# A change to a kernel

A Trainium2 kernel in raw Bass. Each change is traced through the code before it is run; then its result is given, and at the end why.

## The inputs

From the reference program:

~~~python
D_MODEL = 1024
BATCH = 1
SEQ = 512
DEPTH = 2
HEAD_DIM = 64
N_TOK_HEADS = 12
N_KV_HEADS = 3
GQA_GROUP = N_TOK_HEADS // N_KV_HEADS
N_MEM_HEADS = 4
N_MEM = 256
Q_W = N_TOK_HEADS * HEAD_DIM
KV_W = N_KV_HEADS * HEAD_DIM
QM_W = N_MEM_HEADS * HEAD_DIM
IN_W = Q_W + 2 * KV_W + QM_W
MIX_WIDTH = Q_W + QM_W
D_FF = -(-8 * D_MODEL // (3 * 256)) * 256
N_MIXERS = 3
BLOCK = 128
A_RADIUS = 128
C_GROUPS = ((128, 1), (512, 4), (2048, 16))
ROPE_THETA = 500000.0
ROPE_DIMS = HEAD_DIM // 4
AXIAL_THETA = 10000.0
GRID_W = 64
EPS = 1e-6
N_A = (DEPTH + 2) // N_MIXERS
N_B = (DEPTH + 1) // N_MIXERS
ATTN_SCALE = HEAD_DIM ** -0.5
DEPTH_2 = 1
RW_HEADS = 8
RW_HEAD_DIM = 64
RW_DIM = RW_HEADS * RW_HEAD_DIM
W_LORA = 64
A_LORA = 64
G_LORA = 128
GN_EPS = 64e-5
MLA_HEADS = 8
QK_NOPE = 64
QK_ROPE = 32
V_HEAD = 64
Q_LORA = 384
KV_LORA = 256
ROPE_THETA_2 = 10000.0
Q_BLOCK = 128
N_GROUPS = 4
EXPERTS_PER_GROUP = 8
N_EXPERTS = N_GROUPS * EXPERTS_PER_GROUP
TOP_K = 2
D_EXPERT = 256
def setup_inputs(seed=0):
    out = dict(first_inputs(seed))
    for name, value in second_inputs(seed + 1).items():
        if name != "x":
            out[name + "_2"] = value
    return out
def setup_inputs(seed=0):
    import zlib
    import numpy as np
    out = dict(_drawn_inputs(seed))
    spreads = {}
    factors = {'mem_norm_g': 2.865,
     'attn_sink': 8.0,
     'qk_norm_g': 7.762,
     'g_ffn_post': 2.87,
     'mix_norm_g_2': 5.446,
     'rw_w_up_2': 27.824,
     'rw_a0_2': 5.454,
     'rw_k_k_2': 24.824,
     'rw_k_a_2': 3.383,
     'rw_gn_w_2': 46.59,
     'rw_gn_b_2': 55.077,
     'mla_g_qa_2': 8.0,
     'mla_g_kva_2': 7.623,
     'ffn_norm_g_2': 14.521,
     'moe_b_group_2': 38.606,
     'moe_b_router_2': 44.701,
     'final_norm_g_2': 7.788}
    for name, (base, spread) in spreads.items():
        noise = np.random.default_rng([zlib.crc32(name.encode()), seed]).standard_normal(out[name].shape)
        drawn = base * np.exp(spread * noise) if base else spread * noise
        out[name] = __import__('jax').numpy.asarray(drawn.astype(out[name].dtype))
    for name, factor in factors.items():
        out[name] = (out[name] * factor).astype(out[name].dtype)
    return out
~~~

## The kernel

This version passes the check below. Parts that the changes do not touch are left out, as marked.

~~~python
from contextlib import ExitStack, nullcontext
import numpy as np
import concourse.bass as bass
from concourse import mybir
F32 = mybir.dt.float32
I32 = mybir.dt.int32
F32R = mybir.dt.float32r
U32 = mybir.dt.uint32
ALU = mybir.AluOpType
ACT = mybir.ActivationFunctionType
AX = mybir.AxisListType.X
P = 128
NT = 4
S = 512
# ... lines 15 to 22 left out
def const_table():
    parts, at = [], [0]
    def put(name, a):
# ... lines 26 to 29 left out
        CONST[name] = (at[0], at[0] + a.shape[1])
        at[0] += a.shape[1]
# ... lines 32 to 49 left out
    up = lambda n: (sc // (2 * n) == tc // (2 * n)) & (sc % (2 * n) < n) & (tc % (2 * n) >= n)
# ... lines 51 to 85 left out
    last = None
class Mark:
    counting = True
    def __init__(self, sem, by, step=1):
        self.sem, self.by, self.step, self.n, self.at = sem, by, step, 0, {}
    def up(self, *name):
        self.n += self.step
        self.at[name] = self.n
        self.by.last = (self.sem, self.n)
        return self.sem, self.step
    def __getitem__(self, name):
        name = name if isinstance(name, tuple) else (name,)
        return self.sem, (self.at.get(name, self.step) if Mark.counting else self.at[name])
def build(nc, I, out, hn_scr, y_scr, x_scr, consts):
    with ExitStack() as ctx:
# ... lines 101 to 120 left out
        X = i4(Xf)
# ... lines 122 to 157 left out
        def at(name, col, n):
# ... lines 159 to 169 left out
        def bank(e, key, by, step, of=allb):
# ... lines 171 to 179 left out
        held = lambda *key: ps[seat.get(key, 0) if Mark.counting else seat[key]]
# ... lines 181 to 261 left out
        CKf = at("CK", 2048, 1152)
        CK = i4(CKf)
        CQf = at("CQ", 3200, 1536)
        CQ = i4(CQf)
        SCf = at("SC", 4736, 1536)
        SC, SCK = i4(SCf), i4(at("SCK", 13952, 1024))
        QDT, KDT = k3(at("QDT", 6272, 1536)), k3(at("KDT", 7808, 1024))
# ... lines 269 to 325 left out
        def a_split(e, hi, view, *name):
            e.wait_ge(*v_half[name])
            e.activation(view(hi[1]), view(hi[0]), ACT.Copy).then_inc(*a_half.up(*name))
# ... lines 329 to 356 left out
        def a_mkv_bank(e, l, i):
            e.wait_ge(*p_mkv["mkv", l, i])
            bk = held("mkv", l, i)
            e.activation(KM[:, i, :], bk[:, 0:256], ACT.Copy).then_inc(*a_mkv.up("km", l, i))
            e.activation(VM[:, i, :], bk[:, 256:512], ACT.Copy).then_inc(*a_mkv.up("vm", l, i))
# ... lines 362 to 380 left out
        def a_mkv_turn(e, l, i, hp):
            e.wait_ge(*p_mkv["kms", l, i, hp])
            e.activation(KMS[:, :, 2 * hp:2 * hp + 2, i * P:(i + 1) * P], held("kms", l, i, hp).rearrange(
                "p (v h q) -> p v h q", v=2, h=2), ACT.Copy).then_inc(*a_mkv.up("kms", l, i, hp))
# ... lines 385 to 547 left out
        def a_qkv_bank(e, l, i, c):
            c0, n = CHUNKS[c]
            e.wait_ge(*p_qkv["qkv", l, i, c])
            e.activation(QKV[:, i, c0:c0 + n], held("qkv", l, i, c)[:, 0:n], ACT.Copy).then_inc(*a_qkv.up("out", l, i, c))
# ... lines 552 to 555 left out
        def v_rotate(e, m, dst1, dst2, x1, x2, c, s, t1, t2, *name):
            e.wait_ge(*vec.last)
            e.tensor_tensor(t1, x1, s, ALU.mult).then_inc(*m.up(*name, 1))
# ... lines 559 to 564 left out
            e.tensor_tensor(dst2, dst2, t1, ALU.add).then_inc(*m.up(*name))
# ... lines 566 to 610 left out
        PTC = at("PTC", 24064, 2048).rearrange("p (k n) -> p k n", k=4)
# ... lines 612 to 701 left out
        def a_divisors(e, u, last):
# ... lines 703 to 705 left out
            e.activation(RDEN, held("r", u["name"])[:, 0:256], ACT.Copy).then_inc(*a_att.up("r", u["name"]))
        def turned(u, k):
            return p_att[("turned", u["name"]) if k == u["n"] // P - 1 else ("t", u["name"], k)]
        def a_turns(e, u, old):
            if old:
                e.wait_ge(*p_att["pv", old])
            for k in range(u["n"] // P):
                if not on_vec(k):
                    e.wait_ge(*turned(u, k))
                    e.activation(u["pt"][:, k, :], held("t", u["name"], k), ACT.Copy).then_inc(*a_att.up("pt", u["name"], k))
# ... lines 716 to 740 left out
        def v_out(e, u):
            e.wait_ge(*p_att["pv", u["name"]])
            e.wait_ge(*a_att["r", u["name"]])
            two = lambda ap: ap[:, 0:256].rearrange("p (m q) -> p m q", m=2)
            e.tensor_tensor(u["o"], two(held("o", u["name"])), two(RDEN), ALU.mult).then_inc(*v_att.up("o", u["name"]))
# ... lines 746 to 781 left out
        def a_prepare(e, l, g, i):
# ... lines 783 to 786 left out
            e.activation(QST[:, gb, :, i * P:(i + 1) * P], held("q", l, g, i).rearrange("p (h q) -> p h q", h=4),
                         ACT.Copy).then_inc(*a_att.up("q", l, g, i))
            if g < 3:
                e.wait_ge(*p_att["k", l, g, i])
                e.activation(KST[:, gb, :, i * P:(i + 1) * P], held("k", l, g, i)[:, 0:256].rearrange(
                    "p (v q) -> p v q", v=2), ACT.Copy).then_inc(*a_att.up("k", l, g, i))
# ... lines 793 to 937 left out
        def v_post_end(e, tag):
            v_post_step(e, tag, NT)
            v_post.at[(*tag, "end")] = v_post.n
        def a_post_step(e, tag, i):
# ... lines 942 to 947 left out
            if i and z["split"]:
                hi = z["split"][0]
                for x in ((), (), (), range(NT))[i - 1] if tag == ("dn", 1) else (i - 1,):
                    e.wait_ge(*v_half[(*tag, x)])
                    e.activation(tile_of(x)(hi[1]), tile_of(x)(hi[0]), ACT.Copy).then_inc(*a_half.up(*tag, x))
# ... lines 953 to 1020 left out
        def a_o_high(e, l, i):
            e.wait_ge(*v_half["O", l, i])
            e.activation(tile_of(i)(T16r), tile_of(i)(T16f), ACT.Copy).then_inc(*a_half.up("O", l, i))
        def a_wo(e, l):
# ... lines 1025 to 1028 left out
            for k in range(4):
                e.wait_ge(*v_half["W", l, k])
                e.activation(WOH[l][k][1], WOH[l][k][0], ACT.Copy).then_inc(*a_half.up("W", l, k))
# ... lines 1032 to 1051 left out
        def p_gate_bank(e, l, c, q, j, ts=slice(0, 512)):
            wv = halves(GUJ(l, c))
            by = (v_gu, ("t1" if j == 0 else "t2", l, c, q))
# ... lines 1055 to 1060 left out
        def p_gate_up(e, l):
# ... lines 1062 to 1064 left out
            first = [(q, j) for q in range(2) for j in range(2)]
            for q, j in first:
                if (q, j) == first[-1]:
# ... lines 1068 to 1070 left out
            for q, j in first:
                p_gate_bank(e, l, 0, q, j, slice(256, 512))
            slot_done[GUJ(l, 0)] = (p_gu, (l, 0, 1, 1))
            for c in range(1, 11):
                e.wait_ge(*a_half["w", GUJ(l, c), 3072])
                for q, j in first:
                    p_gate_bank(e, l, c, q, j)
                slot_done[GUJ(l, c)] = (p_gu, (l, c, 1, 1))
        def v_gate_up(e, l):
            for c in range(11):
                for q in range(2):
# ... lines 1082 to 1084 left out
                    e.scalar_tensor_tensor(TMPG[q], TMPG[q], 1.0, held("gu", l, c, q, 0), ALU.add, ALU.mult).then_inc(
                        *v_gu.up("t1", l, c, q))
# ... lines 1087 to 1197 left out
        Z = k3(at("Z", 0, 7168))
# ... lines 1199 to 1218 left out
        def p_columns(e):
            first = p_rows(e, 0)
# ... lines 1221 to 1225 left out
            for s4, (c0, nc_) in enumerate(ZC):
# ... lines 1227 to 1236 left out
                for c in range(c0, c0 + nc_):
                    p_column_part(e, c, range(8))
                    if s4 >= 2:
                        for _ in range(s4 - 1):
                            next(first, None)
                slot_done[ZJ[s4]] = (p_z, ("z", c0 + nc_ - 1))
            for _ in first:
                pass
        def v_columns(e):
            first = v_rows(e, 0)
            for t, s, b in ((w0h, "rw_w0_2", None), (a0h, "rw_a0_2", None), (oka, "rw_k_a_2", 1.0)):
                e.tensor_scalar(t, gcol(s)[:, 0:4], 0.5 if b is None else -1.0, b, ALU.mult, *(() if b is None else (ALU.add,))
                                ).then_inc(*v_z.up("column", s))
            e.wait_ge(*d_xio["out"])
            for b_ in range(2):
                e.memset(ZI[:, b_, 0:1], 0.0).then_inc(*v_z.up("zero", b_))
            mu = gcol("rw_mu_2")
            for s4, (c0, nc_) in enumerate(ZC):
                for q in range(nc_):
                    if q == ZTAKE[s4]:
                        v_take(e, ZJ[s4 + 1], 4096)
                    c = c0 + q
                    zi, zc = ZI[:, c % 2, :], Z[:, c, :]
                    e.wait_ge(*a_z["zi", c])
                    e.tensor_tensor(zc, zi[:, 0:512], zi[:, 1:513], ALU.subtract).then_inc(*v_z.up("step", c))
                    e.wait_ge(*vec.last)
                    e.scalar_tensor_tensor(zc, zc, mu[:, c:c + 1], zi[:, 1:513], ALU.mult, ALU.add).then_inc(*v_z.up("z", c))
                    if s4 >= 2:
                        for _ in range(s4 - 1):
                            next(first, None)
                if s4 == 0:
                    e.wait_ge(*a_z["tanh", 13])
                    e.tensor_scalar(Z[:, 13, :], Z[:, 13, :], 0.5, 0.5, ALU.mult, ALU.add).then_inc(*v_z.up("g"))
            for _ in first:
                pass
        def a_columns(e):
            first = a_rows(e, 0)
            seen = 0
            for s4, (c0, nc_) in enumerate(ZC):
                for q in range(nc_):
                    if q == ZTAKE[s4]:
                        a_take(e, ZJ[s4 + 1], 4096)
                    c = c0 + q
                    e.wait_ge(*p_z["z", c])
                    if seen < 2:
                        e.wait_ge(*v_z["zero", 1])
                    else:
                        e.wait_ge(*v_z["z", before_c[c]])
                    seen += 1
                    e.activation(ZI[:, c % 2, 1:513], held("z", c), ACT.Copy).then_inc(*a_z.up("zi", c))
                    if s4 >= 2:
                        for _ in range(s4 - 1):
                            next(first, None)
                if s4 == 0:
                    e.wait_ge(*v_z["z", 13])
                    e.activation(Z[0:64, 12, :], Z[0:64, 12, :], ACT.Tanh).then_inc(*a_z.up("tanh", 12))
                    e.activation(Z[:, 13, :], Z[:, 13, :], ACT.Tanh, scale=0.5).then_inc(*a_z.up("tanh", 13))
            for _ in first:
                pass
        zorder = [c0 + q for c0, nc_ in ZC for q in range(nc_)]
        before_c = {c: [d for d in zorder[:x] if d % 2 == c % 2][-1] for x, c in enumerate(zorder) if x >= 2}
        p_rw, v_rw, a_rw, g_rw = [mark(n, o) for n, o in (
            ("rw_bank", pe), ("rw_step", vec), ("rw_moved", act), ("rw_mask", pool))]
        v4 = lambda ap: ap.rearrange("p (m n) -> p m n", m=4)
        i8 = lambda ap: ap.rearrange("p (i n) -> p i n", i=8)
        by_half = lambda ap, cc: ap.rearrange("p (m c n) -> p m c n", c=2, n=64)[:, :, cc, :]
        SETS = []
        for q, base_ in enumerate((place("SET0", 0, 2560), at("SET1", 7168, 2560))):
            SETS.append((v4(base_[:, 0:1024]), base_[:, 1024:1536], base_[:, 1536:2048], base_[:, 2048:2560], small(8)))
        y_, yc, q_ = [place(n, 2560 + 512 * q, 512) for q, n in enumerate(("yv", "yc", "yq"))]
        o_ = [9728]
        def buf(name, n):
            o_[0] += n
            return at(name, o_[0] - n, n)
        VT = [v4(buf(f"Vt{x}", 512)) for x in range(2)]
        GMS = [i8(buf(f"GM{x}", 2048)) for x in range(2)]
        Kt, Bt, Q2 = [v4(buf(n, 512)) for n in ("Kt", "Bt", "Q2")]
        XX, AU, PP = [i8(buf(n, 1024)) for n in ("XX", "AU", "PP")]
        RT = [buf(f"RT{x}", 512) for x in range(2)]
        T1b = i8(buf("T1b", 512))
        LM = [i8(buf(f"LM{x}", 512)) for x in range(2)]
        Fm, Ec, Sst = buf("Fm", 512), buf("Ec", 512), buf("Sst", 512)
        o_[0] = 24576
        T0, T1, T2, T3, T4, T5 = [buf(f"T{x}", 512) for x in range(6)]
        LOW, HIGH = slice(0, 64), slice(64, 128)
        SIDES = (LOW, HIGH)
        C1 = -0.5 * float(np.exp(-0.5))
        LEVELS = (2, 4, 8, 16, 32)
        misc = slot(MISCJ)
        wu, au, gu = misc[0:64, 0:512], misc[64:128, 0:512], misc[:, 512:1024]
        def item(it):
            hh, m = it // 4, it % 4
            return m, hh, slice(64 * hh, 64 * hh + 64)
        pairs = [(m, m + 4) for m in range(4)]
        SEL = {n: k_(n).rearrange("p (h d) -> p h d", h=2)[:, :, 0] for n in ("bones", "bmean")}
        SS = [small(8) for _ in range(2)]
        over_rows = lambda ap: ap.unsqueeze(2).broadcast_to((P, 8, 64))
        by_head = lambda ap: ap.rearrange("p (i n) -> p i n", n=64)
        def p_by_token(e, name, src, sel, by, step):
            bk = bank(e, name, by, step, sideb)
            for m in range(4):
                t = mm(e, bk[:, 2 * m:2 * m + 2], src[:, m * P:(m + 1) * P], SEL[sel], True, True)
            t.then_inc(*p_rw.up(*name))
        def p_to_rows(e, name, src, by, step):
            bk = bank(e, name, by, step, sideb)
            for m in range(4):
                t = mm(e, bk[:, m * P:(m + 1) * P], src[:, m * P:(m + 1) * P], ident, True, True)
            t.then_inc(*p_rw.up(*name))
        def p_rows(e, j):
            D_ = SETS[j % 2]
            cs = slice(j * P, (j + 1) * P)
            loaded(e, MISCJ)
            e.wait_ge(*v_z["g"])
            bk = bank(e, ("w", j), a_rw, ("w", j), sideb)
            mm(e, bk, wu[:, cs], Z[0:64, 12, :], True, True).then_inc(*p_rw.up("w", j))
            bk = bank(e, ("a", j), a_rw, ("a", j), sideb)
            mm(e, bk, au[:, cs], Z[64:128, 12, :], True, True).then_inc(*p_rw.up("a", j))
            yield from (1, 2)
            e.wait_ge(*a_rw["kk2", j])
            p_by_token(e, ("ss", j), D_[3], "bones", v_rw, ("ss", j))
            yield from (3, 4, 5)
            if j == 0:
                p_unread(e, 10, sideb)
            e.wait_ge(*a_rw["kk", j])
            p_to_rows(e, ("kkb", j), RT[0], v_rw, ("kkn", j))
            yield from (6, 7, 8, 9, 10, 11)
            e.wait_ge(*v_rw["rk", j])
            bk = bank(e, ("bon", j), v_rw, ("ready", j), sideb)
            mm(e, bk, k_("bones"), T1, True, True).then_inc(*p_rw.up("bon", j))
            yield from (12, 13)
        def a_rows(e, j):
            js, BON = slice(j, j + 1), SETS[j % 2][3]
            k0_ = Z[:, 4 + j, :]
            if j:
                e.wait_ge(*v_rw["ready", j - 1])
            if j > 1:
                e.wait_ge(*v_rw["yb", j - 2])
            e.wait_ge(*v_z["z", 4 + j])
            e.activation(BON, k0_, ACT.Square, scale=gcol("rw_k_k_2")[:, js]).then_inc(*a_rw.up("kk2", j))
            e.activation(T5, k0_, ACT.Copy, scale=gcol("rw_k_k_2")[:, js]).then_inc(*a_rw.up("kk1", j))
            e.wait_ge(*p_rw["w", j])
            e.activation(T0, held("w", j), ACT.Tanh, bias=w0h[:, js], scale=0.5).then_inc(*a_rw.up("w", j))
            e.wait_ge(*p_rw["a", j])
            e.activation(T4, held("a", j), ACT.Tanh, bias=a0h[:, js], scale=0.5).then_inc(*a_rw.up("a", j))
            yield from (1, 2)
            e.wait_ge(*v_rw["scan", j])
            e.activation(T2, T1, ACT.Exp).then_inc(*a_rw.up("up", j))
            e.activation(T3, T1, ACT.Exp, scale=-1.0).then_inc(*a_rw.up("down", j))
            yield 3
            e.wait_ge(*v_rw["shift", j])
            e.activation(T0, T0, ACT.Exp).then_inc(*a_rw.up("e0", j))
            yield 4
            e.wait_ge(*v_rw["kkr", j])
            e.activation(by_head(RT[0]), over_rows(SS[0]), ACT.Sqrt).then_inc(*a_rw.up("kk", j))
            yield from (5, 6, 7)
            e.wait_ge(*v_rw["at", j])
            e.wait_ge(*v_rw["a", j])
            e.activation(T0, T4, ACT.Identity, bias=oka[:, js], scale=gcol("rw_k_a_2")[:, js]).then_inc(*a_rw.up("ka", j))
            yield from (8, 9, 10, 11, 12, 13)
        def v_rows(e, j):
            ARt, KH, BH, BON, Wc = SETS[j % 2]
            r_, k0_, v_ = Z[:, j, :], Z[:, 4 + j, :], Z[:, 8 + j, :]
            js = slice(j, j + 1)
            yield 1
            e.wait_ge(*a_rw["w", j])
            e.tensor_scalar(T0, T0, C1, C1, ALU.mult, ALU.add).then_inc(*v_rw.up("w", j))
            e.wait_ge(*vec.last)
            e.tensor_tensor_scan(T1, k_("keep"), T0, 0.0, ALU.mult, ALU.add).then_inc(*v_rw.up("scan", j))
            yield 2
            e.wait_ge(*vec.last)
            e.tensor_tensor(T0, T1, T0, ALU.subtract).then_inc(*v_rw.up("shift", j))
# ... lines 1408 to 1412 left out
            e.wait_ge(*a_rw["a", j])
            e.tensor_scalar(T4, T4, 0.5, 0.5, ALU.mult, ALU.add).then_inc(*v_rw.up("a", j))
            yield from (4, 5)
            e.wait_ge(*a_rw["up", j])
            e.tensor_tensor(ARt[:, :, 128:256], v4(T2), v4(r_), ALU.mult).then_inc(*v_rw.up("rt", j))
# ... lines 1418 to 1420 left out
            e.wait_ge(*a_rw["e0", j])
            e.wait_ge(*vec.last)
            e.scalar_tensor_tensor(ARt[:, :, 0:128], v4(T0), -1.0, v4(T5), ALU.mult, ALU.mult).then_inc(*v_rw.up("at", j))
# ... lines 1424 to 1426 left out
            e.wait_ge(*a_rw["ka", j])
# ... lines 1428 to 1443 left out
        def p_group_norm(e, j):
# ... lines 1445 to 1448 left out
            e.wait_ge(*a_rw["sq", j])
            p_by_token(e, ("var", j), q_, "bmean", v_rw, ("var", j))
            yield from (4, 5, 6)
            e.wait_ge(*a_rw["dev", j])
# ... lines 1453 to 1456 left out
        def a_group_norm(e, j):
# ... lines 1458 to 1460 left out
            e.activation(q_, yc, ACT.Square).then_inc(*a_rw.up("sq", j))
            yield from (3, 4, 5)
            e.wait_ge(*v_rw["rdev", j])
            e.activation(by_head(RT[1]), over_rows(SS[1]), ACT.Sqrt).then_inc(*a_rw.up("dev", j))
            yield from (6, 7, 8)
            e.wait_ge(*v_rw["yn", j])
            e.activation(yc, yc, ACT.Identity, bias=gcol("rw_gn_b_2")[:, js], scale=gcol("rw_gn_w_2")[:, js]).then_inc(
                *a_rw.up("yw", j))
            yield from (9, 10)
        def v_group_norm(e, j):
# ... lines 1471 to 1483 left out
            e.wait_ge(*a_rw["yw", j])
# ... lines 1485 to 1489 left out
        def p_front(e, j):
# ... lines 1491 to 1499 left out
                    for x, L in ((0, BH), (128, KH)):
                        for cc, cr in enumerate(SIDES):
                            for hh, hs in enumerate(SIDES):
                                o0 = m % 2 * 256 + x
                                t = mm(e, bks[hh][cr, o0:o0 + 128].rearrange("p (x n) -> p x n", x=2), of_chunk(L, m, cc)[hs],
                                       ARt[hs, m, :].rearrange("p (x c n) -> p x c n", x=2, c=2)[:, :, cc, :], True, True)
                t.then_inc(*p_rw.up("gm", j, mp))
                yield
            bks = [bank(e, ("low", j, hh), v_rw, ("low", j, hh), mainb) for hh in range(2)]
            for m in range(4):
                for cc, cr in enumerate(SIDES):
                    for hh, hs in enumerate(SIDES):
                        t = mm(e, bks[hh][cr, m * 64:m * 64 + 64], ARt[hs, m, 64 * cc:64 * cc + 64], of_chunk(BH, m, cc)[hs],
                               True, True)
            t.then_inc(*p_rw.up("low", j))
            for x, src in enumerate((lambda m: v_[:, m * P:(m + 1) * P], lambda m: KH[:, m * P:(m + 1) * P],
                                     lambda m: BH[:, m * P:(m + 1) * P], lambda m: ARt[:, m, 0:128])):
                bk = bank(e, ("T", j, x), a_rw, ("T", j, x), mainb)
                for m in range(4):
                    t = tr(e, bk[:, m * P:(m + 1) * P], src(m))
                t.then_inc(*p_rw.up("T", j, x))
                if x % 2:
                    yield
            bk = bank(e, ("us", j), a_rw, ("us", j), mainb)
            e.wait_ge(*v_rw["gm", j, 1, 1])
            e.wait_ge(*a_rw["T", j, 0])
            for it in range(8):
                m, hh, hs = item(it)
                for cr in SIDES:
                    t = mm(e, bk[cr, it * 64:it * 64 + 64], GM[cr, it, 128:192], Vt[cr, m, hs], True, True)
            t.then_inc(*p_rw.up("us", j))
            yield
        def a_front(e, j):
            yield
            yield
            halves_of = lambda ap: ap.rearrange("p (m h n) -> p m h n", m=4, h=2)
            for x, dst in enumerate((VT[j % 2], Kt, Bt)):
                e.wait_ge(*p_rw["T", j, x])
                e.activation(dst, v4(held("T", j, x)), ACT.Copy).then_inc(*a_rw.up("T", j, x))
                if x == 1:
                    yield
            e.wait_ge(*p_rw["T", j, 3])
            e.activation(AU.rearrange("p (h m) n -> p m h n", h=2)[:, :, :, 0:64], halves_of(held("T", j, 3)), ACT.Copy).then_inc(
                *a_rw.up("T", j, 3))
            yield
            e.wait_ge(*p_rw["us", j])
            e.activation(AU[:, :, 64:128], i8(held("us", j)), ACT.Copy).then_inc(*a_rw.up("us", j))
            yield
        def v_front(e, j):
            GM = GMS[j % 2]
            if j > 1:
                e.wait_ge(*p_rw["y", j - 2])
            for mp in range(2):
                e.wait_ge(*p_rw["gm", j, mp])
                for hh in range(2):
                    e.tensor_tensor(GM[:, 4 * hh + 2 * mp:4 * hh + 2 * mp + 2, :],
                                    held("gm", j, mp, hh).rearrange("p (i n) -> p i n", i=2),
                                    k_("mgram").unsqueeze(1).broadcast_to((P, 2, 256)), ALU.mult).then_inc(
                        *v_rw.up("gm", j, mp, hh))
                yield
            e.wait_ge(*p_rw["low", j])
            if j:
                e.wait_ge(*p_rw["pp", j - 1, 1])
            for hh in range(2):
                e.tensor_tensor(XX[:, 4 * hh:4 * hh + 4, 0:64], held("low", j, hh)[:, 0:256].rearrange("p (m n) -> p m n", m=4),
                                k_("low1").unsqueeze(1).broadcast_to((P, 4, 64)), ALU.mult).then_inc(*v_rw.up("low", j, hh))
            e.wait_ge(*v_rw["gm", j, 1, 1])
            e.tensor_tensor(XX[:, :, 64:128], GM[:, :, 0:64], k_("up1").unsqueeze(1).broadcast_to((P, 8, 64)), ALU.mult).then_inc(
                *v_rw.up("up", j))
            yield
            e.wait_ge(*vec.last)
            e.tensor_tensor(XX.rearrange("p i (x n) -> p i x n", x=2), XX.rearrange("p i (x n) -> p i x n", x=2),
                            k_("ident64").unsqueeze(1).unsqueeze(1).broadcast_to((P, 8, 2, 64)), ALU.add).then_inc(
                *v_rw.up("x0", j))
            yield
            yield
        def p_middle(e, j):
            GM, Vt = GMS[j % 2], VT[j % 2]
            if j == 0:
                p_unread(e, 8, mainb)
# ... lines 1580 to 1610 stand in the diff
                        t = mm(e, bk[cr, r * P:r * P + 128], XX[cr, it, 64:128], AU[cr, it, :], True, True)
                t.then_inc(*p_rw.up("pp", j, q))
            yield
            eb_ = [bank(e, ("e", j, cc), v_rw, ("e", j, cc), mainb) for cc in range(2)]
            for two in pairs:
                for cc, cr in enumerate(SIDES):
                    for it in two:
                        m, hh, hs = item(it)
                        mm(e, eb_[cc][hs, m * 64:m * 64 + 64], Kt[cr, m, hs], Vt[cr, m, hs], m == 0, False)
            fb = [bank(e, ("f", j, cc), v_rw, ("f", j, cc), mainb) for cc in range(2)]
            e.wait_ge(*a_rw["pp", j, 1])
            for two in pairs:
                for cc, cr in enumerate(SIDES):
                    for it in two:
                        m, hh, hs = item(it)
                        t = mm(e, fb[cc][hs, m * 64:m * 64 + 64], PP[cr, it, 0:64], Bt[cr, m, hs], True, True)
            t.then_inc(*p_rw.up("f", j))
            yield
            for two in pairs:
                for cc, cr in enumerate(SIDES):
                    for it in two:
                        m, hh, hs = item(it)
                        t = mm(e, eb_[cc][hs, m * 64:m * 64 + 64], Bt[cr, m, hs], PP[cr, it, 64:128], False, True)
            t.then_inc(*p_rw.up("e", j))
            qb = [bank(e, ("q2", j, cc), v_rw, ("q2", j, cc), mainb) for cc in range(2)]
            for two in pairs:
                for cc, cr in enumerate(SIDES):
                    for it in two:
                        m, hh, hs = item(it)
                        t = mm(e, qb[cc][hs, m * 64:m * 64 + 64], PP[cr, it, 0:64], GM[cr, it, 64:128], True, True)
            t.then_inc(*p_rw.up("q2", j))
            yb = [bank(e, ("out", j, cc), v_rw, ("y", j, cc), sideb) for cc in range(2)]
            for two in pairs:
                for cc, cr in enumerate(SIDES):
                    for it in two:
                        m, hh, hs = item(it)
                        mm(e, yb[cc][hs, m * 64:m * 64 + 64], PP[cr, it, 64:128], GM[cr, it, 64:128], m == 0, False)
                for cc, cr in enumerate(SIDES):
                    for it in two:
                        m, hh, hs = item(it)
                        mm(e, yb[cc][hs, m * 64:m * 64 + 64], Vt[cr, m, hs], GM[cr, it, 192:256], False, False)
# ... lines 1652 to 1662 stand in the diff
                e.wait_ge(*p_rw["pp", j, q])
                e.activation(PP[:, 4 * q:4 * q + 4, :], v4(held("pp", j, q)), ACT.Copy).then_inc(*a_rw.up("pp", j, q))
            yield
            yield
            yield
        def v_middle(e, j):
            ARt, KH, BH, BON, Wc = SETS[j % 2]
            m4 = lambda ap: ap[:, 0:256].rearrange("p (m n) -> p m n", m=4)
# ... lines 1671 to 1683 stand in the diff
                e.tensor_tensor(by_half(Fm, cc), m4(held("f", j, cc)), k_("ident64").unsqueeze(1).broadcast_to((P, 4, 64)),
                                ALU.add).then_inc(*v_rw.up("f", j, cc))
            yield
            e.wait_ge(*p_rw["e", j])
            for cc in range(2):
                e.tensor_tensor(by_half(Ec, cc), m4(held("e", j, cc)),
                                Wc.rearrange("p (m c) -> p m c", c=2)[:, :, cc:cc + 1].broadcast_to((P, 4, 64)),
                                ALU.mult).then_inc(*v_rw.up("e", j, cc))
            e.wait_ge(*vec.last)
            e.tensor_copy(Sst[:, 64:128], Ec[:, 0:64]).then_inc(*v_rw.up("st", j, 0))
            e.wait_ge(*p_rw["q2", j])
            for cc, cr in enumerate(SIDES):
                e.tensor_tensor(Q2[:, :, cr], m4(held("q2", j, cc)), ARt[:, :, 128 + 64 * cc:192 + 64 * cc], ALU.add).then_inc(
                    *v_rw.up("q2", j, cc))
            yield
        def p_cq_first(e, of):
            loaded(e, CQJ)
            w = slot_w(384)(slot(CQJ))
            bk = bank(e, ("cq", 0), a_la, ("cq", 0), of)
            for k in range(8):
                t = mm(e, bk[:, 0:384], HT[:, k, 0:P], w[:, k, :], k == 0, k == 7)
                if k == 7:
                    t.then_inc(*p_la.up("cq", 0))
                yield
        def p_scan(e, j):
            of, beside = mainb, iter(())
            if j == 3:
                p_gate(e, j, mainb)
                first = seat["gate", j] + 1
                assert first < 6
                of = Turn([b for b in range(6) if b not in (first - 1, first)])
                beside = p_cq_first(e, Turn([first]))
            for c in range(1, 7):
                bk = bank(e, ("st", j, c), v_rw, ("st", j, c), of)
                e.wait_ge(*v_rw["st", j, c - 1])
                for hh in range(2):
                    hs = slice(64 * hh, 64 * hh + 64)
                    t = mm(e, bk[hs, 0:64], Fm[hs, c * 64:c * 64 + 64], Sst[hs, c * 64:c * 64 + 64], True, True)
                t.then_inc(*p_rw.up("st", j, c))
                next(beside, None)
                yield
            for _ in beside:
                pass
            e.wait_ge(*v_rw["st", j, 6])
            e.wait_ge(*v_rw["q2", j, 1])
            for two in pairs:
                for cc, cr in enumerate(SIDES):
                    for it in two:
                        m, hh, hs = item(it)
                        c = 2 * m + cc
                        if c:
                            t = mm(e, held("out", j, cc)[hs, m * 64:m * 64 + 64], Sst[hs, c * 64:c * 64 + 64], Q2[hs, m, cr],
                                   False, True)
            t.then_inc(*p_rw.up("y", j))
            yield
        def a_scan(e, j):
            for _ in range(7):
                yield
        def v_scan(e, j):
            Wc = SETS[j % 2][4]
            beside = v_angles(e) if j == 3 else iter(())
            for c in range(1, 7):
                e.wait_ge(*p_rw["st", j, c])
                e.wait_ge(*v_rw["st", j, c - 1])
                e.scalar_tensor_tensor(Sst[:, c * 64 + 64:c * 64 + 128], held("st", j, c)[:, 0:64], Wc[:, c:c + 1],
                                       Ec[:, c * 64:c * 64 + 64], ALU.mult, ALU.add).then_inc(*v_rw.up("st", j, c))
                next(beside, None)
                yield
            for _ in beside:
                pass
            e.wait_ge(*p_rw["y", j])
            for cc in range(2):
                e.tensor_copy(by_half(y_, cc), held("out", j, cc)[:, 0:256].rearrange("p (m n) -> p m n", m=4)).then_inc(
                    *v_rw.up("y", j, cc))
            yield
        def g_masks(e, j):
            GM = GMS[j % 2]
            for lv, n in enumerate(LEVELS):
                x = lv % 2
# ... lines 1763 to 1771 stand in the diff
            for _ in main:
                next(other, None)
            for _ in other:
                pass
        def recurrence(e, front, middle, scan, group_norm, rows):
            for _ in front(e, 0):
                pass
            for j in range(4):
                def side(j=j):
                    if j:
                        yield from group_norm(e, j - 1)
                    if j < 3:
                        yield from rows(e, j + 1)
                together(middle(e, j), side())
                together(scan(e, j), front(e, j + 1) if j < 3 else iter(()))
        p_la, v_la, a_la = mark("la_bank", pe), mark("la_step", vec), mark("la_moved", act)
        KF = at("KF", 3200, 3072).rearrange("p (i h d) -> p i h d", i=4, h=8)
        YMT = k3(at("YMT", 6272, 2048))
        QS = at("QS", 8832, 3072).rearrange("p (i h d) -> p i h d", i=4, h=8)
        QTh, KTh = [at(n, c, 2048).rearrange("p (h t) -> p h t", h=4) for n, c in (("QTh", 11904), ("KTh", 13952))]
        VV = at("VV", 22016, 2048).rearrange("p (i h d) -> p i h d", i=4, h=8)
        TMP = at("TMP", 26112, 512)
        GX = both("GX", 0, 4096)
        YR = Z[:, 0:4, :]
        posf = small(4)
        ang, nn, cosm, sinm = [TMP[:, 64 * q:64 * q + 64] for q in range(4)]
        a3 = lambda ap: ap.rearrange("p (i c) -> p i c", i=4)
        even = lambda n: a_la if n % 2 == 0 else v_la
        def v_angles(e):
            ni = TMP[:, 256:320].bitcast(I32)
            def step(name="step"):
                e.wait_ge(*vec.last)
                return v_la.up(name)
            e.wait_ge(*d_small["all"])
            e.wait_ge(*a_rw["e0", 3])
            mk = step()
            e.tensor_copy(posf, posi.bitcast(I32)).then_inc(*mk)
            yield
            mk = step()
            e.tensor_tensor(a3(ang), posf.unsqueeze(2).broadcast_to((P, 4, 16)), k_("invf").unsqueeze(1).broadcast_to((P, 4, 16)),
                            ALU.mult).then_inc(*mk)
            yield
            mk = step()
            e.tensor_scalar(nn, ang, float(1 / (2 * np.pi)), None, ALU.mult).then_inc(*mk)
            yield
            mk = step()
            e.tensor_copy(ni, nn).then_inc(*mk)
            yield
            mk = step()
            e.tensor_copy(nn, ni).then_inc(*mk)
            yield
            c1 = 6.28125
            c2 = float(np.float32(np.round((2 * np.pi - c1) * 2 ** 20) / 2 ** 20))
            c3 = float(2 * np.pi - c1 - c2)
            for c_ in (c1, c2, c3):
                mk = step()
                e.scalar_tensor_tensor(ang, nn, -c_, ang, ALU.mult, ALU.add).then_inc(*mk)
                yield
            pi_ = 3.1415925
            mk = step()
            e.tensor_scalar(ang, ang, pi_, -pi_, ALU.min, ALU.max).then_inc(*mk)
            yield
            mk = step()
            e.tensor_scalar(nn, ang, -1.0, None, ALU.mult).then_inc(*mk)
            yield
            mk = step()
            e.tensor_tensor(nn, nn, ang, ALU.max).then_inc(*mk)
            yield
            mk = step("ang")
            e.tensor_scalar(nn, nn, -1.0, float(np.pi / 2), ALU.mult, ALU.add).then_inc(*mk)
            yield
        def p_latent(e, other):
            for name, j_, n, x in (("cq", CQJ, 384, 0), ("ck", CKJ, 288, 0)):
                loaded(e, j_)
                w = slot_w(n)(slot(j_))
                for i in range(NT):
                    if (name, i) != ("cq", 0):
                        bk = bank(e, (name, i), even(i), (name, i))
                        for k in range(8):
                            t = mm(e, bk[:, 0:n], HT[:, k, i * P:(i + 1) * P], w[:, k, :], k == 0, k == 7)
# ... lines 1852 to 1894 left out
        def a_latent(e, other):
# ... lines 1896 to 1898 left out
            for name, dst, n in (("cq", CQ, 384), ("ck", CK, 288)):
                for i in range(NT):
                    if i % 2 == 0:
                        e.wait_ge(*p_la[name, i])
                        e.activation(dst[:, i, :], held(name, i)[:, 0:n], ACT.Copy).then_inc(*a_la.up(name, i))
# ... lines 1904 to 1911 left out
            for i in range(NT):
                e.wait_ge(*p_la["qu", i, 0])
                e.activation(QS[:, i, 0:4, :], held("qu", i, 0)[:, 0:384].rearrange("p (h d) -> p h d", h=4),
                             ACT.Copy).then_inc(*a_la.up("qu", i, 0))
            for i in range(NT):
                for h in range(2):
                    e.wait_ge(*p_la["kv", i, h])
                    b4 = held("kv", i, h).rearrange("p (h d) -> p h d", h=4)
                    e.activation(KF[:, i, 4 * h:4 * h + 4, 0:64], b4[:, :, 0:64], ACT.Copy).then_inc(*a_la.up("k", i, h))
                    e.activation(VV[:, i, 4 * h:4 * h + 4, :], b4[:, :, 64:128], ACT.Copy).then_inc(*a_la.up("v", i, h))
            for q in range(4):
                a_split(e, GX, chunk(1024 * q), "gx", q)
            for g in range(2):
                for s, dst in ((0, QTh), (1, KTh)):
                    for h in (0, 2):
                        e.wait_ge(*p_la["hT", g, s, h])
                        e.activation(dst[0:96, h, :], held("hT", g, s, h)[0:96, :], ACT.Copy).then_inc(
# ... lines 1929 to 1973 left out
        SG = at("SG", 12928, 2048).rearrange("p (b t) -> p b t", b=4)
        MH, ML = both("MH", U0 + 2048, 4096), both("ML", U0 + 8832, 4096)
        MT = k3(ML[0])
        HN = [at("HN0", 25600, 1024), PB2, at("HN2", 24576, 1024), at("HN3", 12928, 1024)]
# ... lines 1978 to 2116 left out
        def v_out_stage(e):
# ... lines 2118 to 2120 left out
            for h in range(2):
                if h == 0:
                    v_take(e, OUTJ(1), 4096)
                for i in range(NT):
                    xs = X[:, i, 512 * h:512 * h + 512]
                    e.wait_ge(*p_ou["ou", h, i])
                    e.tensor_tensor(xs, xs, held("ou", h, i), ALU.add).then_inc(*v_ou.up("x", h, i))
# ... lines 2128 to 2152 left out
        RB = [at("RB0", 13952, 1408), at("RB1", 10368, 2560)]
# ... lines 2154 to 2165 left out
        OHP, OHB = at("OHP", 12928, 1024).rearrange("p (q i n) -> p q i n", q=2, i=4), rbuf(1, 192, 2, 4)
# ... lines 2167 to 2221 left out
            e.tensor_tensor(MM_[:, i, :], OH[:, 0, i, :], OH[:, 1, i, :], ALU.add).then_inc(*v_ro.up("both", i))
# ... lines 2223 to 2259 left out
        def v_router(e):
# ... lines 2261 to 2268 left out
            two = lambda ap: ap.unsqueeze(1).broadcast_to((P, 2, 4, 32))
# ... lines 2270 to 2285 left out
            e.tensor_tensor(TQ, OH, two(pos), ALU.mult).then_inc(*v_ro.up("own_pos"))
# ... lines 2287 to 2391 left out
        WGU = [place("GU0", 16384, 4096), place("GU1", 8192, 4096), at("GU2", 20480, 4096),
               at("GU3", 15360, 4096), place("GU4", 12288, 4096), HTf]
        WDN = [at(f"DN{x}", c, 2048) for x, c in enumerate((0, 6272, 2048, 4096, 8320, 10368))]
        XG = [at("XG0", 25600, 1024), PB2]
        YB = [place("YB0", top + P + 2048, 1024), at("YB1", 24576, 1024)]
        XTm = [place(f"XTm{q}", top + P + 1024 * q, 1024).rearrange("p (k t) -> p k t", k=8) for q in range(2)]
        assert CONST["ident"] == (0, P) and P + 3072 <= NCONST
        ACTB, THm = [[at(f"{n}{q}", c + 256 * q, 256) for q in range(2)] for n, c in (("ACTB", 12928), ("THm", 13952))]
        AT_ = [at(f"AT{q}", 13440 + 256 * q, 256).rearrange("p (k t) -> p k t", k=2) for q in range(2)]
        YL = [place("YL0", U0 + 27648, 512), at("YL1", 14464, 512)]
        NUM = at("NUM", 15232, P)
        OHL = [ap.rearrange("p (i n) -> p i n", i=4) for ap in YL]
        WL = [[ap.rearrange("p (i t) -> p i t", i=2) for ap in two] for two in (
            (XG[0][:, 0:256], XG[0][:, 256:512]), (place("WLB0", U0 + 28160, 256), at("WLB1", 14976, 256)))]
# ... lines 2406 to 2514 left out
        def a_last_places(e, x):
            e.wait_ge(*p_fin["places", x])
            for q in range(2):
                e.activation(WL[x][q], held("places", x)[:, 256 * q:256 * q + 256].rearrange("p (i t) -> p i t", i=2),
                             ACT.Copy).then_inc(*a_fin.up("places", x, q))
# ... lines 2520 to 2581 left out
        def a_expert_down(e, n):
            e.wait_ge(*p_mo["aT", n])
            e.activation(AT_[n % 2], held("aT", n)[:, 0:256].rearrange("p (k t) -> p k t", k=2), ACT.Copy).then_inc(
                *a_mo.up("aT", n))
            if n == LAST:
                e.wait_ge(*p_mo["y", n])
                e.activation(YL[0], held("y", n, 0), ACT.Copy).then_inc(*a_mo.up("y", n, 0))
                e.wait_ge(*p_mo["down", n])
                e.activation(YL[1], held("y", n, 1), ACT.Copy).then_inc(*a_mo.up("y", n, 1))
# ... lines 2591 to 2594 left out
            e.activation(YB[par(n)][:, 0:512], held("y", n, 0), ACT.Copy).then_inc(*a_mo.up("y", n, 0))
# ... lines 2596 to 2652 left out
        YG = [at(f"YG{q}", (20480, 15360)[q // 4] + 1024 * (q % 4), 1024) for q in range(8)]
# ... lines 2654 to 2906 left out
~~~

## The check

Each version is built for the chip and then run in the instruction-level simulator with its race detector on. The run must end, and the outputs must be finite and agree with the reference within bounds. A version can fail by a data race, a semaphore race, a deadlock, NaN or inf, wrong values, a read of memory that it has not written, or a refusal by the build. The simulator fills memory that was never written with NaN and refuses most reads of bytes that still belong to an earlier tile.

## Change 1, to the kernel above

~~~diff
--- before.py
+++ after.py
@@ -1580,31 +1580,33 @@
             for lv, n in enumerate(LEVELS):
                 x = lv % 2
                 e.wait_ge(*g_rw["lm", j, lv])
-                for q in range(2):
+                for q in range(4):
                     bk = bank(e, ("t1", j, lv, q), a_rw, ("t1", j, lv, q), mainb)
                     e.wait_ge(*(v_rw["x", j, lv - 1, q] if lv else v_rw["x0", j]))
-                    for r in range(4):
-                        it = 4 * q + r
+                    for r in range(2):
+                        it = 2 * q + r
                         for cr in SIDES:
                             t = mm(e, bk[cr, r * 64:r * 64 + 64], LM[x][cr, it, :], XX[cr, it, 0:64], True, True)
                     t.then_inc(*p_rw.up("t1", j, lv, q))
-                    yield
-                for q in range(2):
+                    if q % 2:
+                        yield
+                for q in range(4):
                     bk = bank(e, ("x", j, lv, q), v_rw, ("x", j, lv, q), mainb)
                     e.wait_ge(*a_rw["t1", j, lv, q])
-                    for r in range(4):
-                        it = 4 * q + r
+                    for r in range(2):
+                        it = 2 * q + r
                         if n < 32:
                             for cr in SIDES:
                                 mm(e, bk[cr, r * P:r * P + 64], XX[cr, it, 64:128], T1b[cr, it, :], True, True)
                         for cr in SIDES:
                             t = mm(e, bk[cr, r * P + 64:r * P + 128], T1b[cr, it, :], XX[cr, it, 64:128], True, True)
                     t.then_inc(*p_rw.up("x", j, lv, q))
-                    yield
+                    if q % 2:
+                        yield
             e.wait_ge(*a_rw["us", j])
             for q in range(2):
                 bk = bank(e, ("pp", j, q), a_rw, ("pp", j, q), mainb)
-                e.wait_ge(*v_rw["x", j, 4, q])
+                e.wait_ge(*v_rw["x", j, 4, 2 * q + 1])
                 for r in range(4):
                     it = 4 * q + r
                     for cr in SIDES:
@@ -1652,11 +1654,12 @@
             yield
         def a_middle(e, j):
             for lv in range(5):
-                for q in range(2):
+                for q in range(4):
                     e.wait_ge(*p_rw["t1", j, lv, q])
-                    e.activation(T1b[:, 4 * q:4 * q + 4, :], held("t1", j, lv, q)[:, 0:256].rearrange("p (i n) -> p i n", i=4),
+                    e.activation(T1b[:, 2 * q:2 * q + 2, :], held("t1", j, lv, q)[:, 0:P].rearrange("p (i n) -> p i n", i=2),
                                  ACT.Copy).then_inc(*a_rw.up("t1", j, lv, q))
-                    yield
+                    if q % 2:
+                        yield
                 yield
                 yield
             for q in range(2):
@@ -1671,13 +1674,14 @@
             for lv, n in enumerate(LEVELS):
                 yield
                 yield
-                for q in range(2):
+                for q in range(4):
                     a0_ = 0 if n < 32 else 64
-                    xs = XX[:, 4 * q:4 * q + 4, a0_:128]
+                    xs = XX[:, 2 * q:2 * q + 2, a0_:128]
                     e.wait_ge(*p_rw["x", j, lv, q])
                     e.wait_ge(*(v_rw["x", j, lv - 1, q] if lv else v_rw["x0", j]))
-                    e.tensor_tensor(xs, xs, v4(held("x", j, lv, q))[:, :, a0_:128], ALU.add).then_inc(*v_rw.up("x", j, lv, q))
-                    yield
+                    e.tensor_tensor(xs, xs, v4(held("x", j, lv, q))[:, 0:2, a0_:128], ALU.add).then_inc(*v_rw.up("x", j, lv, q))
+                    if q % 2:
+                        yield
             yield
             e.wait_ge(*p_rw["f", j])
             for cc in range(2):
@@ -1763,9 +1767,9 @@
                 if lv == 0:
                     e.wait_ge(*v_rw["gm", j, 1, 1])
                 if lv >= 2:
-                    e.wait_ge(*p_rw["t1", j, lv - 2, 1])
+                    e.wait_ge(*p_rw["t1", j, lv - 2, 3])
                 elif j:
-                    e.wait_ge(*p_rw["t1", j - 1, 4 if lv == 0 else 3, 1])
+                    e.wait_ge(*p_rw["t1", j - 1, 4 if lv == 0 else 3, 3])
                 e.tensor_tensor(LM[x], GM[:, :, 0:64], k_(f"up{n}").unsqueeze(1).broadcast_to((P, 8, 64)),
                                 ALU.mult).then_inc(*g_rw.up("lm", j, lv))
         def together(main, other):
~~~

### Trace

1. Hunks in order.
   - `p_middle`, "t1": two groups of four items become four of two. One `mainb` bank and one `p_rw` increment are taken per group, with a yield after odd q.
   - `p_middle`, "x": the same split.
   - "pp" waits on `v_rw["x", j, 4, 2 * q + 1]`.
   - `a_middle`: T1b slices of two items, PSUM columns 0:P, four `a_rw` increments per level.
   - `v_middle`: XX slices of two items, the first two 128-column blocks of the bank.
   - `g_masks`: waits on group 3 of "t1" instead of group 1.

2. Item coverage. With q = 0, `it = 2 * q + r` gives 0, 1. With q = 2 it gives 4, 5, and with q = 3 it gives 6, 7. All eight items are covered once. ACT writes T1b[:, 0:2], …, [:, 6:8], and VectorE updates the same pairs of XX. The index sets agree on all three engines.

3. PSUM shapes. A "t1" group writes columns 0:64 and 64:128 on both partition halves. The read is `held(...)[:, 0:P]` split into i=2, n=64, so exactly the written columns. An "x" group writes 0:256 when n < 32. `v4(held(...))[:, 0:2, a0_:128]` reads blocks 0 and 1 of a 512-column bank. At n = 32 only 64:128 and 192:256 are written, and a0_ = 64 reads exactly those. The shapes are [128, 2, 64] and [128, 2, 128] on both sides. Each matmul is start and stop, so no partial sum can be lost when another start clears bits in the bank: the Trainium skill on PSUM says a start clears bits, not data. No unwritten PSUM byte is read.

4. Could ACT overwrite T1b while PE still reads the previous level? ACT's write for (lv, q) follows `e.wait_ge(*p_rw["t1", j, lv, q])`. On PE that group stands after every "x" group of lv - 1. The Trainium skill on TensorE states that matmuls start and complete in program order, so its increment implies the earlier T1b reads are over. The same holds from j to j + 1 and closes this.

5. XX. "t1" at lv = 1, q = 2 reads items 4, 5 after `v_rw["x", j, 0, 2]`, whose writer covers `XX[:, 4:6]`. At lv = 0 all groups wait on "x0". VectorE writes XX in place only after `p_rw["x", j, lv, q]`, which follows both the "t1" read of 0:64 and the "x" reads of the same two items. A neighbouring group touches other items. VectorE also waits on its own previous-level increment. At the last level the wait list is complete as well.

6. The "pp" wait. For q = 0, items 0..3 come from VectorE groups 0 and 1, and the wait is on group 1. For q = 1, items 4..7 come from groups 2 and 3, and the wait is on 3. Group 2q increments the same semaphore earlier from VectorE's FIFO queue, so the count for 2q + 1 includes it.

7. LM. GpSimd rewrites `LM[x]` at lv = 2 after `p_rw["t1", j, 0, 3]`, the last reader of level 0. For j > 0, lv = 0 waits on level 4 and lv = 1 on level 3 of j - 1, both at group 3. At lv >= 2, retaining index 1 would have left groups 2 and 3 unprotected; the hunk changes both waits.

8. Bank rotation. p_scan's `range(6)` suggests six banks in `mainb`. In a level the order is t0 t1 t2 t3 x0 x1 x2 x3. x2 reuses t0's bank, x3 reuses t1's, and the next level's t0 reuses t2's and its t2 reuses x0's. Every earlier use names its evacuation (`a_rw` "t1" or `v_rw` "x"). None of these evacuations depends on the matmul that is waiting: x2 needs ACT's t0 copy, which needs only PE's t0. After the last level pp0 reuses t2, pp1 t3, e0 and e1 x0 and x1, f0 and f1 x2 and x3, q2 the pp banks. No cycle appears. The body of `bank` is left out; its arguments carry the releasing step.

9. Interleaving through `together`. Each engine still yields twice for "t1" and twice for "x" per level, since the yields follow q = 1 and q = 3. VectorE's two leading yields and ACT's two trailing yields are untouched. Side work stays at the same ticks, and each tick holds the same items as before. Every new wait targets the same tick or an earlier one.

10. Does anything depend on how many `mainb` banks were taken? Yes: `first = seat["gate", j] + 1` and `assert first < 6`. Each middle took 20 + 8 = 28 banks and now takes 40 + 8 = 48. Four middles add 80, which is 2 mod 6, so the gate's seat moves by two. The assertion fails only if the old seat was 3.

11. The old seat by visible uses before gate(3): four fronts of 4 + 2 + 4 + 1 = 11 (44), three scans of 6 (18), four middles of 28 (112), in all 174, which is 0 mod 6. The new total is 254, which is 2. If the rotation starts at 0 there, the gate sits on 2 and first is 3. If the 14 "z" columns also draw from `mainb`, the new total is 268, which is 4, and first is 5, still below 6. Lines that decide the start (`Turn`, the "z" bank call) are left out, so no failure can be derived.

12. With a legal seat, does the scan's split still hold? Six uses before gate(3) is e0 and five before is e1, so the gate takes e0's bank and `first` takes e1's. VectorE releases both with "e". The remaining four hold f and q2, also released in `v_middle`. The relation is independent of the rotation offset while seat + 1 stays below 6.

13. No SBUF is added. ACT reading PSUM and VectorE adding one PSUM operand to one SBUF operand remain legal.

14. The data paths and moved waits are all accounted for. The riskiest new access is the LM rewrite by GpSimd, closed by the wait on `p_rw["t1", j, lv - 2, 3]`. The one remaining risk is the seat assertion at build, which the visible counts satisfy. The forecast is a pass, with a build refusal as the lesser possibility.

Verdict before the run: it passes the check (chance of passing: 77 in 100).

### Result

The version passed the check. It also gave the right result on a Trainium2 chip.

## Why change 1 passed

A near version failed with a data race:

~~~text
PsumBankConflict: PSUM bank conflict (core 0): Activation READ(ps1) and the earlier PE WRITE(ps1) both use PSUM bank 1, partitions 0-31, and nothing orders them: the earlier instruction is PE instruction #5771 and engine Activation is only synchronized with PE instructions through #5768.
Prior Instruction I-7704 :  PE Matmult out=[dt.float32@ps1_set+192:[[512, 64], [1, 64]]] in=[dt.float32@arena_set+41544:[[53200, 64], [1, 64]], dt.float32@arena_set+45960:[[53200, 64], [1, 64]]] start_tensor_calc=True stop_tensor_calc=True tile_size=(64, 64) tile_position=(0, 0) 
[cut]
~~~

From that version to this one (the hunks that bear on the fault; 2 others are left out):

~~~diff
--- before.py
+++ after.py
@@ -1582,21 +1581,19 @@
                 x = lv % 2
                 e.wait_ge(*g_rw["lm", j, lv])
-                for q in range(2):
+                for q in range(4):
                     bk = bank(e, ("t1", j, lv, q), a_rw, ("t1", j, lv, q), mainb)
-                    for r in range(4):
-                        it = 4 * q + r
-                        if r % 2 == 0:
-                            e.wait_ge(*(v_rw[PART[r // 2], "x", j, lv - 1, q] if lv else v_rw["x0", j]))
+                    e.wait_ge(*(v_rw["x", j, lv - 1, q] if lv else v_rw["x0", j]))
+                    for r in range(2):
+                        it = 2 * q + r
                         for cr in SIDES:
                             t = mm(e, bk[cr, r * 64:r * 64 + 64], LM[x][cr, it, :], XX[cr, it, 0:64], True, True)
-                        if r % 2:
-                            t.then_inc(*p_rw.up(PART[r // 2], "t1", j, lv, q))
-                    yield
-                for q in range(2):
+                    t.then_inc(*p_rw.up("t1", j, lv, q))
+                    if q % 2:
+                        yield
+                for q in range(4):
                     bk = bank(e, ("x", j, lv, q), v_rw, ("x", j, lv, q), mainb)
-                    for r in range(4):
-                        it = 4 * q + r
-                        if r % 2 == 0:
-                            e.wait_ge(*a_rw[PART[r // 2], "t1", j, lv, q])
+                    e.wait_ge(*a_rw["t1", j, lv, q])
+                    for r in range(2):
+                        it = 2 * q + r
                         if n < 32:
                             for cr in SIDES:
@@ -1604,11 +1601,11 @@
                         for cr in SIDES:
                             t = mm(e, bk[cr, r * P + 64:r * P + 128], T1b[cr, it, :], XX[cr, it, 64:128], True, True)
-                        if r % 2:
-                            t.then_inc(*p_rw.up(PART[r // 2], "x", j, lv, q))
-                    yield
+                    t.then_inc(*p_rw.up("x", j, lv, q))
+                    if q % 2:
+                        yield
             e.wait_ge(*a_rw["us", j])
             for q in range(2):
                 bk = bank(e, ("pp", j, q), a_rw, ("pp", j, q), mainb)
-                e.wait_ge(*v_rw["x", j, 4, q])
+                e.wait_ge(*v_rw["x", j, 4, 2 * q + 1])
                 for r in range(4):
                     it = 4 * q + r
@@ -1658,12 +1655,10 @@
         def a_middle(e, j):
             for lv in range(5):
-                for q in range(2):
-                    for z in range(2):
-                        e.wait_ge(*p_rw[PART[z], "t1", j, lv, q])
-                        e.activation(T1b[:, 4 * q + 2 * z:4 * q + 2 * z + 2, :],
-                                     held("t1", j, lv, q)[:, P * z:P * z + P].rearrange("p (i n) -> p i n", i=2),
-                                     ACT.Copy).then_inc(*a_rw.up(PART[z], "t1", j, lv, q))
-                    a_rw.at["t1", j, lv, q] = a_rw.n
-                    yield
+                for q in range(4):
+                    e.wait_ge(*p_rw["t1", j, lv, q])
+                    e.activation(T1b[:, 2 * q:2 * q + 2, :], held("t1", j, lv, q)[:, 0:P].rearrange("p (i n) -> p i n", i=2),
+                                 ACT.Copy).then_inc(*a_rw.up("t1", j, lv, q))
+                    if q % 2:
+                        yield
                 yield
                 yield
@@ -1680,14 +1675,12 @@
                 yield
                 yield
-                for q in range(2):
+                for q in range(4):
                     a0_ = 0 if n < 32 else 64
+                    xs = XX[:, 2 * q:2 * q + 2, a0_:128]
+                    e.wait_ge(*p_rw["x", j, lv, q])
                     e.wait_ge(*(v_rw["x", j, lv - 1, q] if lv else v_rw["x0", j]))
-                    for z in range(2):
-                        xs = XX[:, 4 * q + 2 * z:4 * q + 2 * z + 2, a0_:128]
-                        e.wait_ge(*p_rw[PART[z], "x", j, lv, q])
-                        e.tensor_tensor(xs, xs, v4(held("x", j, lv, q))[:, 2 * z:2 * z + 2, a0_:128], ALU.add).then_inc(
-                            *v_rw.up(PART[z], "x", j, lv, q))
-                    v_rw.at["x", j, lv, q] = v_rw.n
-                    yield
+                    e.tensor_tensor(xs, xs, v4(held("x", j, lv, q))[:, 0:2, a0_:128], ALU.add).then_inc(*v_rw.up("x", j, lv, q))
+                    if q % 2:
+                        yield
             yield
             e.wait_ge(*p_rw["f", j])
~~~

The easiest place to break was pipelining within one PSUM bank: ACT copying a finished pair of items while PE still writes the next pair. In this version `bank(e, ("t1", j, lv, q), ...)` is called for each two-item group, and `t.then_inc(*p_rw.up("t1", j, lv, q))` follows the group's last matmul. ACT's `e.wait_ge(*p_rw["t1", j, lv, q])` therefore comes after every write to the bank it reads, and PE's next group writes another bank.

The near version kept four items per bank and signalled after each pair, with `t.then_inc(*p_rw.up(PART[r // 2], "t1", j, lv, q))`. ACT could then read columns 0:128 while PE wrote the rest. The message shows this: PE's write begins at column 192, which is r = 3 in `r * 64`, and ACT is synchronized only through #5768 while the write is #5771. The written and read columns are likely disjoint; the bank is the same.

The rule comes from the message and from the Trainium skill on PSUM: two engines on one bank and quadrant collide even at disjoint columns. The near version's "x" banks had the same pattern between PE and VectorE (the message shown does not report them).

The trace in hindsight. Steps 1 and 8 decided it: one bank per two-item group, and each reuse named with its evacuation. The trace never put the question of ACT reading one half of a bank while PE writes the other, which is the fault the near run shows; step 14 names the LM rewrite as riskiest instead. Recounted: 28 and 48 banks per middle, 80 = 2 mod 6, 174 = 0, 254 = 2, 268 = 4. Steps 10 to 12 rested on left-out `bank` and `Turn` lines; the build's success shows `assert first < 6` held. Step 8's release inside `bank`, also unseen, is supported by the clean run.

To carry over. When a PSUM group is split so a reader can start earlier, check that each separately signalled part has its own bank or quadrants, or that the reader waits for the last write to the shared bank, or that the writer waits for the reader before it writes the next part; disjoint columns do not help.
